# A change to a kernel

A Trainium2 kernel in raw Bass. Each change is traced through the code before it is run; then its result is given, and at the end why.

## The inputs

From the reference program:

~~~python
D_MODEL = 1024
BATCH = 1
SEQ = 256
DEPTH = 1
D_MIX = D_MODEL
ATTN_HEADS = 8
HEAD_DIM = 64
D_ATTN = ATTN_HEADS * HEAD_DIM
CONV_GROUPS = 8
D_CONV = D_MIX - D_ATTN
CONV_WIDTH = 3
IDX_HEADS = 8
IDX_DIM = 64
MAX_TOPK = 256
Q_BLOCK = 128
PEER_HEADS = 8
PEER_KEYS = 128
PEER_EXPERTS = PEER_KEYS * PEER_KEYS
PEER_HALF = 128
PEER_QDIM = 2 * PEER_HALF
PEER_TOPK = 16
EPS = 1e-6
SPLITS = [D_ATTN, D_ATTN, D_ATTN, D_CONV, D_CONV, D_CONV, IDX_HEADS * IDX_DIM, IDX_DIM, IDX_HEADS]
D_IN = sum(SPLITS)
GRID_W = 64
CTX_LEN = 256
RET_HEADS = 4
RET_DK = 256
RET_DV = 512
RET_CHUNK = 128
FOURIER_GROUPS = 4
FOURIER_DG = 256
D_FF = 2816
ROPE_BASE = 10000.0
N_MOD = 9
RET_QK = RET_HEADS * RET_DK
RET_V = RET_HEADS * RET_DV
FOURIER_W = FOURIER_GROUPS * FOURIER_DG
IN_COLS = 2 * RET_QK + 2 * RET_V + FOURIER_W + 2 * D_MODEL
_drawn_inputs = setup_inputs
def setup_inputs(seed=0):
    out = dict(first_inputs(seed))
    for name, value in second_inputs(seed + 1).items():
        if name != "x":
            out[name + "_2"] = value
    return out
def setup_inputs(seed=0):
    import zlib
    import numpy as np
    out = dict(_drawn_inputs(seed))
    spreads = {}
    factors = {'norm2_w': 3.5,
     'q_norm_w': 8.0,
     'k_norm_w': 8.0,
     'conv_b': 8.0,
     'attn_out_norm_w': 3.962,
     'conv_out_norm_w': 4.451,
     'c_ctx_2': 5.199,
     'b_ada_2': 3.814,
     'norm_ffn1_2': 8.0,
     'norm_mix_2': 8.0,
     'decay_bwd_2': 21.36,
     'ret_gn_w_2': 26.01,
     'norm_ffn2_2': 30.93,
     'norm_final_2': 7.905}
    for name, (base, spread) in spreads.items():
        noise = np.random.default_rng([zlib.crc32(name.encode()), seed]).standard_normal(out[name].shape)
        drawn = base * np.exp(spread * noise) if base else spread * noise
        out[name] = __import__('jax').numpy.asarray(drawn.astype(out[name].dtype))
    for name, factor in factors.items():
        out[name] = (out[name] * factor).astype(out[name].dtype)
    return out
~~~

## The kernel

This version passes the check below. Parts that the changes do not touch are left out, as marked.

~~~python
from contextlib import ExitStack
import numpy as np
import concourse.bass as bass
from concourse import mybir
ALU = mybir.AluOpType
ACT = mybir.ActivationFunctionType
F32 = mybir.dt.float32
F32R = mybir.dt.float32r
U32 = mybir.dt.uint32
AX_X = mybir.AxisListType.X
P = 128
D = 1024
KD = D // P
L = 256
NT = L // P
EPS = 1e-6
BANKS = 8
BANK = 512
HEADS, HD = 8, 64
ATT = HEADS * HD
KA = ATT // P
TOPK = L // 4
PH, PK, PSEL = 8, 128, 16
# ... lines 24 to 64 left out
def shape_constants():
# ... lines 66 to 79 left out
    row, col = (tok // 64).astype(np.float32), (tok % 64).astype(np.float32)
# ... lines 81 to 83 left out
    late = np.concatenate([decay, dft, rope, xi], 1)
# ... lines 85 to 120 left out
def program(nc, dram, out):
# ... lines 122 to 129 left out
    with ExitStack() as ctx:
        def sb(name, width, dt=F32):
            return ctx.enter_context(nc.sbuf_tensor(name, [P, width], dt))
# ... lines 133 to 136 left out
        def sem(name):
            if name not in sems:
                sems[name] = ctx.enter_context(nc.semaphore(name))
            return sems[name]
        psum = ctx.enter_context(nc.psum_tensor("psum", [P, BANKS, BANK], F32))
        ring, ring_r = twin("ring", RING * SLAB)
        x_t = sb("x_t", KD * L)[:].rearrange("p (k t) -> p k t", k=KD)
        h_words, h_words_r = twin("h_t", KD * L)
        h_t, h_lo = (t[:].rearrange("p (k t) -> p k t", k=KD) for t in (h_words, h_words_r))
        prm = sb("prm", PARAM_W)
        early = sb("early", EARLY_W)
        ones = sb("ones", P)
# ... lines 149 to 153 left out
        rstd = sb("rstd", L)
# ... lines 155 to 162 left out
        def param(name):
            at, w = PARAM_AT[name]
            return prm[:, at:at + w]
# ... lines 166 to 168 left out
        ident = const("ident")
        silu_v = silu[:, 0:24].rearrange("p (k s) -> p k s", s=3)
        scale_of = {}
# ... lines 172 to 197 left out
        sq1 = arena[:, G0 + 13064:G0 + 15112].rearrange("p (k t) -> p k t", k=KD)
# ... lines 199 to 229 left out
        stat = small[:, 2568:2584]
# ... lines 231 to 240 left out
        sq2 = small[:, 0:2048].rearrange("p (k t) -> p k t", k=KD)
# ... lines 242 to 281 left out
        group_done = sem("group_done")
        drained = {"act": sem("act_drained"), "dve": sem("dve_drained")}
# ... lines 284 to 286 left out
        groups, index, bank_of, done_at = [], {}, {}, {}
        cycle, at_bank, tenant = list(range(BANKS)), [0], {}
# ... lines 289 to 295 left out
        def emptied(name):
            _, who, count = groups[index[name]]
            return drained[who], count
        block = ctx.enter_context(nc.Block())
        @block.tensor
        def _(pe):
            def begin(name, who):
                bank = cycle[at_bank[0] % len(cycle)]
                at_bank[0] += 1
                if bank in tenant:
                    pe.wait_ge(*tenant[bank])
                count = 1 + sum(g[1] == who for g in groups)
                index[name] = len(groups)
                bank_of[name] = bank
                groups.append((name, who, count))
                tenant[bank] = (drained[who], count)
                return psum[:, bank, :]
            def end(ins):
                ins.then_inc(group_done, 1)
# ... lines 315 to 323 left out
            def release():
                slab_free[used[0] - 1] = (group_done, len(groups))
                while used[0] in early_used:
                    used[0] += 1
            def late_mod_row(m):
                n = late_mods[m]
                pe.wait_ge(landed[slots[n][0]], 16 * slots[n][1])
                row_of(m, ring[:, slots[n][0] * SLAB:(slots[n][0] + 1) * SLAB])
                slab_free[n] = (group_done, len(groups))
                early_used.add(n)
            def gap_mod_row(m):
                j, use = (m - GAP) % 4, (m - GAP) // 4
                pe.wait_ge(gap_landed[j], 16 * (use + 1))
# ... lines 337 to 342 stand in the diff
                for k in range(kb):
                    last = mm(o[:, 0:L], ones[:], sq[:, k, :], k == 0, k == kb - 1)
                end(last)
            turned = [0]
            def mod_turn(m):
                pe.wait_ge(*emptied(f"row{m}"))
                o = begin(f"mod{m}", "act")
                a, w = (0, 1) if MODS[m][0] == "w_ada" else (1, 2)
                for j in range(4):
                    last = mm(o[:, j * w:(j + 1) * w], mod_row_at(m)[:, j * P:(j + 1) * P], const("pick3")[:, a:a + w], True, True)
                end(last)
                turned[0] += 1
# ... lines 355 to 357 left out
            def row_of(m, slab):
                w = slab.rearrange("p (k n) -> p k n", k=KD)
                o = begin(f"row{m}", "act")
                for k in range(KD):
                    g = 32 * (k % 4)
                    last = mm(o[g:g + 32, 0:BANK], silu[:, 3 * k:3 * k + 32], w[:, k, :], k < 4, k >= 4)
# ... lines 364 to 376 left out
            def piece_end(ins, name=None):
                if name:
                    end(ins)
                    piece_of[name] = len(piece_read)
                    piece_read.append((group_done, len(groups)))
                else:
                    mid[0] += 1
                    ins.then_inc(piece_done, 1)
                    piece_read.append((piece_done, mid[0]))
                n = pieces[len(piece_read) - 1][0]
                if len(piece_read) == len(pieces) or pieces[len(piece_read)][0] != n:
                    assert used[0] == n
                    used[0] += 1
                    release()
            def three(o, w_hi, w_lo, a_hi, a_lo, first, last):
# ... lines 392 to 398 stand in the diff
                    for j in range(2):
                        for part in range(kb // KD):
                            (k0, k1, _, _), w_hi, w_lo = next_piece()
                            for k in range(k0, k1):
                                if k in need:
                                    pe.wait_ge(*need.pop(k))
                                last = three(o[:, j * L:(j + 1) * L], w_hi[:, k - k0, :], w_lo[:, k - k0, :],
# ... lines 406 to 411 stand in the diff
                    for part in range(4):
                        (k0, k1, _, _), w_hi, w_lo = next_piece()
                        for t in range(NT):
                            ts = slice(t * P, (t + 1) * P)
                            for k in range(k0, k1):
                                mm(o[t], h_hi[:, k, ts], w_hi[:, k - k0, :], k == 0, False)
                                mm(o[t], h_lo[:, k, ts], w_hi[:, k - k0, :], False, False)
                                last = mm(o[t], h_hi[:, k, ts], w_lo[:, k - k0, :], False, k == KD - 1)
                            if part == 3 and t < NT - 1:
                                end(last)
                        piece_end(last, f"{tag}{NT * i + NT - 1}" if part == 3 else None)
                    piece_of[f"{tag}{NT * i}"] = piece_of[f"{tag}{NT * i + 1}"]
            def norm_need(m):
# ... lines 425 to 431 stand in the diff
                        name = f"{tag}_{'ab'[half]}{i}"
                        o = begin(name, who)
                        for j in range(2):
                            _, w_hi, w_lo = next_piece()
                            for k in range(KD):
                                if k in need:
                                    pe.wait_ge(*need.pop(k))
# ... lines 439 to 446 stand in the diff
                        (k0, k1, _, _), w_hi, w_lo = next_piece()
                        if i == 0:
                            pe.wait_ge(sem("hid_split"), 11 * f + k1 // 2)
                        for k in range(k0, k1):
# ... lines 451 to 469 stand in the diff
            w = next_slab("w_idx", 0).rearrange("p (k n) -> p k n", k=KD)
            o = begin("ik", "act")
            for k in range(KD):
                last = mm(o[:, 0:L], w[:, k, 0:P], h_t[:, k, :], k == 0, k == KD - 1)
            end(last)
            o = begin("iw", "act")
            for t in range(NT):
                for k in range(KD):
                    last = mm(o[:, t * 8:t * 8 + 8], h_t[:, k, t * P:(t + 1) * P], w[:, k, P:P + 8], k == 0, k == KD - 1)
            end(last)
            release()
            pe.wait_ge(*emptied("ik"))
            for t in range(NT):
                for h in range(8):
                    r = 64 * (h % 2)
                    n = (t + 1) * P
                    o = begin(f"is{t}_{h}", "act")
                    end(mm(o[:, 0:n], iq_t[r:r + 64, h // 2, t * P:(t + 1) * P], ik_t[r:r + 64, 0:n], True, True))
            split_feature("q", 2, h1_hi, h_lo_1, "act")
            split_feature("k", 2, h1_hi, h_lo_1, "act")
# ... lines 490 to 513 left out
            for t in range(NT):
                pe.wait_ge(sem("probs"), t + 1)
                for i in range(2 * (t + 1)):
                    o = begin(f"pt{t}_{i}", "act")
                    for j in range(4):
                        h, s = divmod(4 * i + j, t + 1)
                        last = nc.tensor.transpose(o[:, j * P:(j + 1) * P], probs[t][:, h, s * P:(s + 1) * P], ident)
                    end(last)
# ... lines 522 to 524 left out
            for j in range(KA):
                o = begin(f"pv{j}", "act")
                for h in (2 * j, 2 * j + 1):
                    c = (h % 2) * L
                    last = mm(o[:, c:c + P], v_n[:, 0, j * P:(j + 1) * P], p_t0[:, h, :], True, True)
                    for s in range(2):
                        last = mm(o[:, c + P:c + L], v_n[:, s, j * P:(j + 1) * P], p_t1[:, h, s, :], s == 0, s == 1)
                end(last)
            mod_steps(8, 10)
# ... lines 534 to 541 stand in the diff
                split_feature("pq", 2, lambda k: h_hi_2[:, k, :], h_lo_2, "act", need=need, start=2 * i)
                need = None
                if i == 0:
                    pe.wait_ge(sem("subkeys"), 16)
                pe.wait_ge(*emptied(f"pq{2 * i + 1}"))
                for t in range(NT):
                    o = begin(f"ks{t}_{i}", "act")
                    for j in range(4):
                        hp = 4 * i + j
                        last = mm(o[:, j * P:(j + 1) * P], pq_t[:, hp, t * P:(t + 1) * P], subkeys[:, hp, :], True, True)
                    end(last)
            pe.wait_ge(sem("h_n2"), 1)
            for t in range(NT):
                for i in range(2):
                    o = begin(f"ht{t}_{i}", "act")
                    for j in range(4):
                        last = nc.tensor.transpose(o[:, j * P:(j + 1) * P], h_t[:, 4 * i + j, t * P:(t + 1) * P], ident)
                    end(last)
# ... lines 560 to 644 left out
            for n in range(BATCHES):
# ... lines 646 to 650 left out
                if b == 0:
                    for bank in sum_banks[t]:
                        pe.wait_ge(*tenant[bank])
                pe.wait_ge(sem("diag"), n + 1)
                for half, bank in enumerate(sum_banks[t]):
                    last = mm(psum[:, bank, :], diag[:, n % (GBUF // 2), :],
                              rows[BATCH * n % GBUF][:, D + half * BANK:D + (half + 1) * BANK], b == 0, b == PER_TILE - 1)
                last.then_inc(sem("row_free_pe"), 1)
                if b == PER_TILE - 1:
                    for bank in sum_banks[t]:
                        tenant[bank] = (sem("experts"), t + 1)
            assert next(ctx_chunks, "none") == "none" and taken_chunks == CTX_CHUNKS
            cycle[:] = range(BANKS)
            gap_mod_row(22)
# ... lines 665 to 677 stand in the diff
            split_feature("f", 4, h_hi_of, h_lo, "act")
            pe.wait_ge(*emptied("f3"))
            pe.wait_ge(sem("dft"), 16)
            for t in range(NT):
                for g in range(FG):
                    o = begin(f"z{t}_{g}", "act")
                    for k in range(2):
                        last = mm(o[:, 0:BANK], f_t[:, 2 * g + k, t * P:(t + 1) * P],
                                  dft[:, k, :, :].rearrange("p a c -> p (a c)"), k == 0, k == 1)
                    end(last)
            pe.wait_ge(*emptied("z1_3"))
            for i in range(4):
                o = begin(f"mx{i}", "dve")
                for j in range(2):
                    n = 0
                    for t in range(NT):
                        for a in range(2):
                            last = mm(o[:, j * L:(j + 1) * L], dft_z[:, t, i, a, j * P:(j + 1) * P], dft[:, t, a, :],
# ... lines 696 to 698 left out
            split_feature("pf", 4, lambda k: mixed_hi[:, k, :], mixed_lo, "dve",
                          need={k: emptied(f"mx{k // 2}") for k in range(0, KD, 2)})
# ... lines 701 to 705 left out
            def scores(h):
                for name, keys in (("sc", rk_t), ("cs", kc_t)):
# ... lines 708 to 712 left out
                    end(last)
            scores(0)
            for h in range(RH):
                for t in range(NT):
                    o = begin(f"o{h}_{t}", "dve")
                    for name, weights_, values in (("sc", sc_t, rv), ("cs", cs_t, vc)):
                        pe.wait_ge(*emptied(f"{name}{h}"))
                        for s in range(NT):
                            last = mm(o[:, 0:DV], weights_[h % 2][:, s, t * P:(t + 1) * P], values[:, s, h * DV:(h + 1) * DV],
                                      name == "sc" and s == 0, name == "cs" and s == 1)
                    end(last)
                if h + 1 < RH:
                    scores(h + 1)
                for t in range(NT):
                    pe.wait_ge(*emptied(f"o{h}_{t}"))
                    o = begin(f"ot{h}_{t}", "dve")
                    for j in range(4):
                        last = nc.tensor.transpose(o[:, j * P:(j + 1) * P], o_n[t][:, j * P:(j + 1) * P], ident)
                    end(last)
# ... lines 732 to 742 stand in the diff
            sp.dma_start(prm[:], dram["params"]).then_inc(sem("params"), 16)
            for n, (name, i, words) in enumerate(slabs):
                slot, _, replaced = slots[n]
                if slabs[n][:2] == ("peer_wq", 1):
                    sp.wait_ge(sem("y_mix"), 2 * KA)
# ... lines 748 to 755 left out
                if n == 1:
                    sp.dma_start(x_t.rearrange("p k t -> p (k t)"), dram["x"]).then_inc(sem("x_landed"), 16)
                    sp.dma_start(early[:], dram["early"]).then_inc(sem("early_landed"), 16)
                if n == second_at + SPLIT_RING - 1:
# ... lines 760 to 764 left out
                    for dst, at, w in ((late_decay, 0, LATE_DECAY), (rope, LATE_DECAY + LATE_DFT, LATE_ROPE),
                                       (late_xi, LATE_DECAY + LATE_DFT + LATE_ROPE, LATE_XI)):
                        s = "p m t i -> p (m t i)" if w == LATE_DECAY else "p a t -> p (a t)"
                        sp.dma_start(dst.rearrange(s), dram["late"][:, at:at + w]).then_inc(sem("late"), 16)
                    for j in range(2):
                        sp.wait_ge(group_done, index[f"row{GAP + j}"] + 1)
                        sp.dma_start(gap_slab[j], dram["w_ada_2"][MODS[GAP + 4 + j][1]]).then_inc(gap_landed[j], 16)
                    sp.wait_ge(group_done, index["row27"] + 1)
                    sp.dma_start(dft.rearrange("p k a c -> p (k a c)"),
                                 dram["late"][:, LATE_DECAY:LATE_DECAY + LATE_DFT]).then_inc(sem("dft"), 16)
            sp.wait_ge(sem("out_ready"), 1)
            sp.dma_start(out, h_t.rearrange("p k t -> p (k t)")).then_inc(sem("stored"), 16)
# ... lines 777 to 806 left out
        @block.scalar
        def _(act):
            taken, roots = [0], [0]
            def root(ap):
# ... lines 811 to 816 stand in the diff
                    i = hi_count[0]
                    hi_count[0] += 1
                    if i >= PIECES:
                        act.wait_ge(*piece_read[i - PIECES])
# ... lines 821 to 828 left out
            def take(name):
                _, who, count = groups[index[name]]
                if name in piece_of:
                    ahead(name)
                taken[0] += 1
                assert who == "act" and count == taken[0], (name, who, count, taken[0])
                act.wait_ge(group_done, index[name] + 1)
                return psum[:, bank_of[name], :]
            def drain(ins):
                ins.then_inc(drained["act"], 1)
            def flat(ap):
                return ap.rearrange("p a t -> p (a t)")
            def copy_out(name, dst, func=ACT.Copy, width=BANK, scale=1.0):
                drain(nc.scalar.activation(dst, take(name)[:, 0:width], func, scale=scale))
            def square(tag, dst, src, kb):
                nc.scalar.activation(flat(dst[:, 0:kb, :]), flat(src), ACT.Square).then_inc(sem("sq_" + tag), 1)
            def normed_hi(m, shift, hi):
                for k in range(KD):
                    act.wait_ge(sem("h_scaled"), KD * m + k + 1)
# ... lines 848 to 850 left out
            def mod_row_of(m):
                if 2 <= m < GAP:
                    act.wait_ge(group_done, index[f"mod{m - 2}"] + 1)
# ... lines 854 to 868 left out
            def norm_hi(tag, m, shift, names, sq=sq2, hi=h_hi, then=(), row=None):
                for k in range(KD):
                    if names:
                        name = names[k * len(names) // KD]
                        ahead(name)
                        act.wait_ge(*emptied(name))
# ... lines 875 to 883 stand in the diff
                h, a = divmod(n, 2)
                if n >= 2:
                    act.wait_ge(sem("decay_used"), n - 1)
                nc.scalar.activation(decay_tmp[:, a], late_decay[:, a].rearrange("p t i -> p (t i)"), ACT.Exp,
                                     scale=lg[:, 4 * a + h:4 * a + h + 1]).then_inc(sem("decay_exp"), 1)
            def xi_of(h):
# ... lines 890 to 893 left out
                for a in range(2):
                    last = nc.scalar.activation(xi[:, h % 2, a, :], late_xi[:, a, :], ACT.Exp,
                                                scale=lg[:, 4 * a + h:4 * a + h + 1])
                last.then_inc(sem("xi"), 1)
            def split_ff_act(tag, f, turns):
                for i in range(12):
                    if i < 11:
                        for m in turns[2 * i - 2:2 * i] if i else ():
                            mod_turned(m)
                        drain(nc.scalar.activation(flat(hid[:, 2 * i:2 * i + 2, :]), take(f"{tag}_a{i}"), ACT.Silu))
# ... lines 904 to 910 left out
                        act.wait_ge(*emptied(f"{tag}_b{i - 1}"))
                        nc.scalar.activation(flat(hid_hi[:, 2 * i - 2:2 * i, :]), flat(hid[:, 2 * i - 2:2 * i, :]),
                                             ACT.Copy).then_inc(sem("hid_hi"), 1)
            act.wait_ge(sem("params"), 16)
# ... lines 915 to 927 stand in the diff
            copy_out("ik", ik_t, width=L)
            copy_out("iw", iw.rearrange("p t h -> p (t h)"), width=16)
            for t in range(NT):
# ... lines 931 to 935 left out
            for a, tag in ((0, "q"), (1, "k")):
                for i in range(2):
                    o = take(f"{tag}{i}")
                    nc.scalar.activation(flat(raw[:, a, 2 * i:2 * i + 2, :]), o, ACT.Copy)
                    drain(nc.scalar.activation(flat(raw_sq[:, a, 2 * i:2 * i + 2, :]), o, ACT.Square))
            for i in range(2):
                copy_out(f"cc{i}", flat(gate_c[:, 2 * i:2 * i + 2, :]))
            for a in range(2):
                for i in range(2):
                    root(flat(raw_sq[:, a, 2 * i:2 * i + 2, :]))
# ... lines 946 to 950 left out
            for t in range(NT):
                act.wait_ge(sem("shifted"), t + 1)
                nc.scalar.activation(probs[t], probs[t], ACT.Exp, scale=ATT_SCALE).then_inc(sem("exped"), 1)
# ... lines 954 to 962 left out
            for j in range(KA):
                o = take(f"pv{j}")
                nc.scalar.activation(y_att[0:64, j, :], o[0:64, 0:L], ACT.Copy)
                drain(nc.scalar.activation(y_att[64:128, j, :], o[64:128, L:2 * L], ACT.Copy))
            mod_steps(8, 10)
            act.wait_ge(sem("y_mix"), KA)
            act.wait_ge(drained["act"], taken[0])
            square("att", sq1, y_att, KA)
            nc.scalar.activation(flat(h_hi_1[:, KA:KD, :]), flat(y_mix[:, KA:KD, :]), ACT.Copy).then_inc(sem("y_hi"), 1)
            root(rstd[:])
            for j in range(KA):
                act.wait_ge(sem("y_mix"), KA + j + 1)
# ... lines 975 to 988 left out
            def context():
# ... lines 990 to 994 left out
                for i in range(11):
# ... lines 996 to 998 left out
                    drain(nc.scalar.activation(flat(hid_c[:, 2 * i:2 * i + 2, :]), take(f"fc_a{i}"), ACT.Silu))
# ... lines 1000 to 1015 left out
            def gate_and_diagonal(n):
# ... lines 1017 to 1019 left out
                for s in (1, 0):
                    nc.scalar.activation(weights[:, n % 8, s:s + 1], gate[:, BATCH * n + s:BATCH * n + s + 1], ACT.Identity,
                                         scale=acts[:, n % 8, s:s + 1]).then_inc(sem("weights"), 1)
                act.wait_ge(sem("weights"), BATCH * (n + 1))
                act.wait_ge(sem("row_free_pe"), n + 1)
                nc.scalar.activation(diag[:, n % (GBUF // 2), :], ident, ACT.Identity,
                                     scale=weights[:, n % 8, 0:1]).then_inc(sem("diag"), 1)
            act.wait_ge(sem("lg"), 1)
            for a in range(2):
                for t in range(NT):
                    at = EARLY_AT["age"][0] + 2 * a + t
                    for h in range(RH):
                        c = (a * NT + t) * RH + h
                        last = nc.scalar.activation(fade[:, c:c + 1], early[:, at:at + 1], ACT.Exp,
                                                    scale=lg[:, 4 * a + h:4 * a + h + 1])
# ... lines 1035 to 1057 left out
            act.wait_ge(sem("late"), 48)
# ... lines 1059 to 1066 left out
            for t in range(NT):
                for g in range(FG):
                    o = take(f"z{t}_{g}")
                    nc.scalar.activation(dft_z[:, t, g, 0, :], o[:, 0:256], ACT.Copy)
                    drain(nc.scalar.activation(dft_z[:, t, g, 1, :], o[:, 256:512], ACT.Copy, scale=-1.0))
            for i in range(4):
                act.wait_ge(group_done, index[f"mx{i}"] + 1)
# ... lines 1074 to 1084 left out
            for h in range(RH):
                for t in range(NT):
                    root(stat[:, 8:9])
# ... lines 1088 to 1095 left out
                                     ACT.Copy).then_inc(sem("m_hi"), 1)
            norm_hi("x3", 4, mod2_v[:, 6, :, 0], [f"w2o{i}" for i in range(4)], row=29)
            split_ff_act("f2", 1, (29,))
            norm_hi("fin", None, None, [f"f2_y{i}" for i in range(8)])
# ... lines 1100 to 1106 stand in the diff
                steps[s.name] = steps.get(s.name, 0) + 1
                v.wait_ge(s, steps[s.name])
            lo_count = [first_pieces]
            def split_until(q):
# ... lines 1111 to 1119 left out
            def take(name):
                _, who, count = groups[index[name]]
                if name in piece_of:
                    ahead(name)
                taken[0] += 1
                assert who == "dve" and count == taken[0], (name, who, count, taken[0])
                v.wait_ge(group_done, index[name] + 1)
                return psum[:, bank_of[name], :]
            def drain(ins):
                step(ins, drained["dve"])
            def flat(ap):
                return ap.rearrange("p a t -> p (a t)")
            TT, TS, STT = nc.vector.tensor_tensor, nc.vector.tensor_scalar, nc.vector.scalar_tensor_tensor
# ... lines 1133 to 1142 stand in the diff
                step(TT(dst, src, rstd[:].unsqueeze(1).to_broadcast([P, KD, L]), ALU.mult))
                for k in range(KD):
                    last = TS(dst[:, k, :], dst[:, k, :], scale_of[tag][:, k:k + 1], shift[:, k:k + 1], ALU.mult, ALU.add)
                    if k < KD - 1:
                        last.then_inc(chain, 1)
                        steps[chain.name] += 1
                step(last, sem("h_" + tag))
            def rest(dst, src, hi, s):
# ... lines 1151 to 1164 stand in the diff
                        v.wait_ge(sem("h_hi"), KD * m + b + 1)
                        STT(lo[:, b, :], h_t[:, b, :], shift[:, b:b + 1], hi[:, b, :].bitcast(F32), ALU.add,
                            ALU.subtract).then_inc(sem("h_split"), 1)
                if lo is not h_lo:
                    v.wait_ge(sem("h_split"), KD * (m + 1))
                    for k in range(KD):
                        TS(h_t[:, k, :], h_t[:, k, :], shift[:, k:k + 1], None, ALU.add).then_inc(sem("h_whole"), 1)
                    v.wait_ge(sem("h_whole"), KD * (m + 1))
                    step(nc.vector.memset(stat[:, 0:1], 0.0), sem("h_" + tag))
            def decay(n):
# ... lines 1175 to 1180 left out
                else:
                    step(TT(decay_tmp[:, 1], decay_tmp[:, 1], mask, ALU.mult))
                    step(TT(flat(decay_t[:, h]), flat(decay_t[:, h]), decay_tmp[:, 1], ALU.add), sem("decay_used"))
            def fade_scores(h):
                v.wait_ge(sem("fade"), 1)
                v.wait_ge(sem("xi"), h + 1)
                for t in range(NT):
                    c = [(a * NT + t) * RH + h for a in range(2)]
                    step(TS(ctx_decay[:, h, t, :], xi[:, h % 2, 0, :], fade[:, c[0]:c[0] + 1], None, ALU.mult))
                    step(STT(ctx_decay[:, h, t, :], xi[:, h % 2, 1, :], fade[:, c[1]:c[1] + 1], ctx_decay[:, h, t, :],
                             ALU.mult, ALU.add), sem("ctx_decay") if t == NT - 1 else chain)
# ... lines 1192 to 1195 left out
            def split_ff_dve(tag, f, gate):
                for i in range(12):
# ... lines 1198 to 1202 left out
                    if i < 11:
# ... lines 1204 to 1206 left out
                        drain(TT(hb, hb, o, ALU.mult))
# ... lines 1208 to 1215 left out
                for i in range(8):
                    drain(STT(x_t[:, i, :], take(f"{tag}_y{i}")[:, 0:L], gate[:, i:i + 1], x_t[:, i, :],
# ... lines 1218 to 1222 left out
            def residual(names, dst, gate, per):
                n = 0
                for name in names:
                    o = take(name)
                    for j in range(per):
                        ins = STT(dst[:, n, :], o[:, j * L:(j + 1) * L], gate[:, n:n + 1], dst[:, n, :], ALU.mult, ALU.add)
# ... lines 1229 to 1231 left out
                    drain(ins)
            nc.vector.memset(silu[:, 24:56], 0.0).then_inc(sem("silu_pad"), 1)
            step(nc.vector.memset(ones[:], 1.0), sem("ones"))
            v.wait_ge(sem("params"), 16)
            step(STT(lg_z, param("decay"), -1.0, param("decay"), ALU.mult, ALU.max), sem("lg_abs"))
# ... lines 1237 to 1250 left out
            step(STT(lg, lg_s, -2.0, lg_e, ALU.mult, ALU.add), sem("lg"))
# ... lines 1252 to 1255 left out
            for t in range(NT):
# ... lines 1257 to 1259 left out
                for h in range(8):
                    v.wait_ge(*emptied(f"is{t}_{h}"))
                    if h == 0:
                        ins = TS(idx[:, t, 0:n], relu[:, (8 * t + h) % 4, 0:n], iw[:, t, 0:1], None, ALU.mult)
                    else:
                        ins = STT(idx[:, t, 0:n], relu[:, (8 * t + h) % 4, 0:n], iw[:, t, h:h + 1], idx[:, t, 0:n],
                                  ALU.mult, ALU.add)
                    step(ins, sem("relu_used"))
# ... lines 1268 to 1277 left out
            for a, tag, dst in ((0, "q", q_t), (1, "k", k_t)):
                for i in range(2):
                    rs = flat(raw_sq[:, a, 2 * i:2 * i + 2, :])
                    root(f"{tag}ss{i}", rs, BANK, HD)
                    step(STT(flat(dst[:, 2 * i:2 * i + 2, :]), flat(raw[:, a, 2 * i:2 * i + 2, :]),
                             param(f"{tag}_norm_w")[:, 0:1], rs, ALU.mult, ALU.mult), sem("qk_ready"))
            for i in range(2):
                o = take(f"cx{i}").rearrange("p (j t) -> p j t", j=2)
                v.wait_ge(*emptied(f"cc{i}"))
                drain(TT(padded[:, 2 * i:2 * i + 2, 2:2 + L], gate_c[:, 2 * i:2 * i + 2, :], o, ALU.mult))
# ... lines 1288 to 1293 left out
            for i in range(2):
                o = take(f"cb{i}")
                yc = flat(y_conv[:, 2 * i:2 * i + 2, :])
                drain(TT(yc, yc, o, ALU.mult))
            step(nc.vector.memset(stat[:, 0:1], 0.0), sem("y_conv"))
            def logits(t):
                n, per = (t + 1) * P, 4 // (t + 1)
                for i in range(2 * (t + 1)):
                    o = take(f"at{t}_{i}").rearrange("p (h s) -> p h s", h=per)
                    first = 4 * (i // 2) + i % 2
                    drain(TT(probs[t][:, first:first + 2 * per - 1:2, :], o,
# ... lines 1305 to 1333 left out
            def top16(rows_of):
# ... lines 1335 to 1340 left out
                for n, stage in enumerate(stages):
                    for r, row in enumerate(rows_of):
                        if n:
                            v.wait_ge(chain, mark[r])
                        stage(*row).then_inc(chain, 1)
                        steps[chain.name] = mark[r] = steps.get(chain.name, 0) + 1
                v.wait_ge(chain, steps[chain.name])
            def choose_experts(t):
# ... lines 1349 to 1352 left out
                hi = half_i.rearrange("p (a n) -> p a n", a=2)
                hid_ = half_id.rearrange("p (a n) -> p a n", a=2)
                two = [P, 2, PSEL, PSEL]
                for g in range(PH // 2):
# ... lines 1357 to 1361 left out
                    step(TT(combo.rearrange("p h (i j) -> p h i j", i=PSEL),
                            tv[:, hs, 0, :].unsqueeze(3).to_broadcast(two), tv[:, hs, 1, :].unsqueeze(2).to_broadcast(two),
                            ALU.add), sem("combined"))
# ... lines 1365 to 1392 left out
            def expert_residual(t):
                for i in range(2):
                    o = take(f"yt{t}_{i}")
                    for j in range(4):
                        k = 4 * i + j
                        xs = x_t[:, k, t * P:(t + 1) * P]
                        ins = STT(xs, o[:, j * P:(j + 1) * P], mod1[:, 40 + k:41 + k], xs, ALU.mult, ALU.add)
                        if j < 3:
                            step(ins)
                    drain(ins)
            def context():
# ... lines 1404 to 1413 left out
                for i in range(11):
# ... lines 1415 to 1418 left out
                    drain(TT(hb, hb, o, ALU.mult))
                for i in range(8):
                    yield done_at[f"fc_y{i}"] + 1
                    drain(STT(ctx_t[:, i, :], take(f"fc_y{i}")[:, 0:L], half_gate["ctx1"][:, i:i + 1], ctx_t[:, i, :],
# ... lines 1423 to 1441 left out
            def sum_batch(n):
                t, b = divmod(n, PER_TILE)
                v.wait_ge(sem("weights"), BATCH * n + 1)
                STT(y_of[t], rows[(BATCH * n + 1) % GBUF][:, D:2 * D], weights[:, n % 8, 1:2], y_of[t],
                    ALU.mult, ALU.add).then_inc(sem("row_free_dve"), 1)
# ... lines 1447 to 1450 left out
            for n in range(BATCHES):
# ... lines 1452 to 1463 left out
                if b == PER_TILE - 1:
                    v.wait_ge(sem("row_free_pe"), GBUF // 2 + n + 1)
                    for half, bank in enumerate(sum_banks[t]):
                        y = y_of[t][:, half * BANK:(half + 1) * BANK]
                        step(TT(y, y, psum[:, bank, :], ALU.add), sem("experts") if half else chain)
# ... lines 1469 to 1471 left out
            step(nc.vector.memset(stat[:, 0:1], 0.0), sem("experts_added"))
            split_until(first_pieces + PIECES - 1)
            split_modulated("x1", 2, param("norm_ffn1_2"), mod2_v[:, 1, :, 0], mod2_v[:, 0, :, 0])
            v.wait_ge(sem("late"), 48)
# ... lines 1476 to 1478 left out
            for i in range(4):
                o = take(f"mx{i}")
                v.wait_ge(sem("mixed_hi"), i + 1)
                drain(TT(flat(mixed_lo[:, 2 * i:2 * i + 2, :]), o, flat(mixed_hi[:, 2 * i:2 * i + 2, :]).bitcast(F32),
                         ALU.subtract))
            v.wait_ge(*emptied("gf3"))
            for i in range(4):
                drain(TT(flat(m_t[:, 2 * i:2 * i + 2, :]), flat(sig[:, 2 * i:2 * i + 2, :]), take(f"pf{i}"), ALU.mult))
# ... lines 1487 to 1489 left out
            for tag, dst, scale in (("rq", rq_t, DK ** -0.5), ("rk", rk_t, 1.0)):
                for h in range(RH):
# ... lines 1492 to 1494 left out
                    drain(STT(rope_tmp, o, scale, sin, ALU.mult, ALU.mult))
# ... lines 1496 to 1500 left out
            def split_gated(h):
                v.wait_ge(sem("rg_hi"), h + 1)
                blocks = slice(4 * h, 4 * h + 4)
# ... lines 1504 to 1506 left out
            def decay_scores(h):
                drain(TT(flat(sc_t[h % 2]), take(f"sc{h}"), flat(decay_t[:, h]), ALU.mult))
                drain(TT(flat(cs_t[h % 2]), take(f"cs{h}"), flat(ctx_decay[:, h]), ALU.mult))
            decay_scores(0)
            for h in range(RH):
                for t in range(NT):
# ... lines 1513 to 1517 left out
                    drain(TS(o_n[t], o, stat[:, 6:7], stat[:, 8:9], ALU.subtract, ALU.mult))
# ... lines 1519 to 1522 left out
                for t in range(NT):
                    o = take(f"ot{h}_{t}")
                    for j in range(4):
                        k = 4 * h + j
                        g = rg_t[:, k, t * P:(t + 1) * P]
                        ins = STT(g, o[:, j * P:(j + 1) * P], param("ret_gn_w_2")[:, k:k + 1], g, ALU.mult, ALU.mult)
                        if j < 3:
                            step(ins)
                    drain(ins)
                step(nc.vector.memset(stat[:, 9:10], 0.0), sem("turned"))
            split_gated(RH - 1)
            v.wait_ge(*emptied("ga3"))
            def split_merged(i):
                v.wait_ge(sem("m_hi"), i + 1)
                two = slice(2 * i, 2 * i + 2)
                rest(flat(m_lo[:, two, :]), flat(m_t[:, two, :]), flat(mixed_hi[:, two, :]), "m_split")
            for i in range(4):
                s = flat(sig[:, 2 * i:2 * i + 2, :])
                m = flat(m_t[:, 2 * i:2 * i + 2, :])
                drain(TT(s, s, take(f"pr{i}"), ALU.mult))
                step(TT(m, m, s, ALU.add), sem("merged"))
                if i:
                    split_merged(i - 1)
            split_merged(3)
# ... lines 1547 to 1555 stand in the diff
    k, n = w.shape
    return np.ascontiguousarray(w.reshape(k // P, P, n // width, width).transpose(2, 1, 0, 3)).reshape(
        n // width, P, k // P * width)
def _columns(vec):
# ... lines 1560 to 1562 left out
def _ffn_pairs(w13):
    w = np.asarray(w13)[0]
    w = w.reshape(D, 2, FF // 256, 256).transpose(0, 2, 1, 3).reshape(D, 2 * FF)
    return _tiles(w, 512)
def _pairs_apart(w):
    return w.reshape(D, RH, DK // 2, 2).transpose(0, 1, 3, 2).reshape(D, RH * DK)
def kernel(**inputs):
# ... lines 1570 to 1572 left out
    early, late = shape_constants()
# ... lines 1574 to 1612 left out
~~~

## The check

Each version is built for the chip and then run in the instruction-level simulator with its race detector on. The run must end, and the outputs must be finite and agree with the reference within bounds. A version can fail by a data race, a semaphore race, a deadlock, NaN or inf, wrong values, a read of memory that it has not written, or a refusal by the build. The simulator fills memory that was never written with NaN and refuses most reads of bytes that still belong to an earlier tile. The race detector takes semaphore waits and drains, with what follows from them, as order. Queue order serves between TensorE's matmuls and transposes, except in the row-tile case below; on another engine it does not order a compute instruction's write after an earlier compute instruction's read, whatever the distance. It also counts as data races, when nothing orders them, two engines on one PSUM bank and 32-partition quadrant, reads included; two matmuls from different row tiles of one tiling mode into one bank and quadrant; and two Pool instructions in which different Q7 cores both read or both write the same 16 partitions, the cores being counted from each operand's start partition. A wait on an engine's compute instruction covers its earlier compute instructions. Most reads of SBUF or PSUM bytes last written under another tensor's name are refused, padding included.

## Change 1, to the kernel above

~~~diff
--- before.py
+++ after.py
@@ -337,6 +337,36 @@
                 row_of(m, gap_slab[j])
             def mm(o, a, b, first, last):
                 return nc.tensor.matmul(o, a, b, start=first, stop=last)
+            def hold():
+                bank = cycle[at_bank[0] % len(cycle)]
+                at_bank[0] += 1
+                if bank in tenant:
+                    pe.wait_ge(*tenant[bank])
+                return bank
+            def settle(name, who, bank, ins, freed=None):
+                index[name], bank_of[name] = len(groups), bank
+                groups.append((name, who, 1 + sum(g[1] == who for g in groups)))
+                tenant[bank] = freed or (drained[who], groups[-1][2])
+                end(ins)
+            sums_at = {}
+            def token_sums(tag, blocks, sq=sq2):
+                if tag not in sums_at:
+                    sums_at[tag] = hold()
+                o = psum[:, sums_at[tag], :]
+                for k in blocks:
+                    pe.wait_ge(sem("sq_" + tag), k + 1)
+                    for t in range(NT):
+                        last = mm(o[:, t:t + 1], sq[:, k, t * P:(t + 1) * P], ones[:, 0:1], k == t == 0, k == KD - 1 and t == NT - 1)
+                if KD - 1 in blocks:
+                    settle("ss_" + tag, "dve", sums_at[tag], last)
+            spread = [0]
+            def spread_root(tag, freed):
+                bank = hold()
+                spread[0] += 1
+                for t in range(NT):
+                    pe.wait_ge(sem("root_diag"), NT * (spread[0] - 1) + t + 1)
+                    last = mm(psum[:, bank, t * P:(t + 1) * P], ones[:], rstd[:, t * P:(t + 1) * P], True, True)
+                settle("rs_" + tag, "norm", bank, last, freed)
             def squares(tag, sq, kb):
                 pe.wait_ge(sem("sq_" + tag), 1)
                 o = begin("ss_" + tag, "dve")
@@ -392,7 +422,7 @@
                 mm(o, w_hi, a_hi, first, False)
                 mm(o, w_hi, a_lo, False, False)
                 return mm(o, w_lo, a_hi, False, last)
-            def split_feature(tag, count, hi, lo, who, kb=KD, need=None, start=0):
+            def split_feature(tag, count, hi, lo, who, kb=KD, need=None, start=0, after=None, m=0, sq=sq2, row=None):
                 need = need or {}
                 for n in range(start, start + count):
                     o = begin(f"{tag}{n}", who)
@@ -406,6 +436,13 @@
                                              hi(k), lo[:, k, :], k == 0, k == kb - 1)
                             ends = j == 1 and part == kb // KD - 1
                             piece_end(last, f"{tag}{n}" if ends else None)
+                    if after and n:
+                        token_sums(after, [2 * n - 2, 2 * n - 1], sq)
+                if after:
+                    token_sums(after, [KD - 2, KD - 1], sq)
+                    if row:
+                        late_mod_row(row)
+                    spread_root(after, (sem("h_scaled"), KD * (m + 1)))
             def split_token(tag, count, h_hi, h_lo):
                 for i in range(count):
                     o = [begin(f"{tag}{NT * i + t}", "act") for t in range(NT)]
@@ -425,7 +462,7 @@
                 return {k: (sem("h_split"), KD * m + k + 1) for k in range(KD)}
             def h_hi_of(k):
                 return h_hi[:, k, :]
-            def split_feed_forward(tag, m, f, turns=()):
+            def split_feed_forward(tag, m, f, after, turns=(), row=None):
                 need = norm_need(m)
                 for i in range(11):
                     for half, who in ((0, "act"), (1, "dve")):
@@ -439,8 +476,8 @@
                                 last = three(o[:, j * L:(j + 1) * L], w_hi[:, k, :], w_lo[:, k, :], h_hi[:, k, :],
                                              h_lo[:, k, :], k == 0, k == KD - 1)
                             piece_end(last, name if j else None)
-                    for m in turns[2 * i:2 * i + 2]:
-                        mod_turn(m)
+                    for late in turns[2 * i:2 * i + 2]:
+                        mod_turn(late)
                 for i in range(8):
                     o = begin(f"{tag}_y{i}", "dve")
                     for part in range(3):
@@ -451,19 +488,20 @@
                             last = three(o[:, 0:L], w_hi[:, k - k0, :], w_lo[:, k - k0, :], hid_hi[:, k, :],
                                          hid_lo[:, k, :], k == 0, k == KF - 1)
                         piece_end(last, f"{tag}_y{i}" if part == 2 else None)
-            def squares_by_block(tag, sq=sq2):
-                o = begin("ss_" + tag, "dve")
-                for k in range(KD):
-                    pe.wait_ge(sem("sq_" + tag), k + 1)
-                    last = mm(o[:, 0:L], ones[:], sq[:, k, :], k == 0, k == KD - 1)
-                end(last)
+                    if i:
+                        token_sums(after, [i - 1])
+                token_sums(after, [KD - 1])
+                if row:
+                    late_mod_row(row)
+                spread_root(after, (sem("h_scaled"), KD * (m + 2)))
             pe.wait_ge(sem("ones"), 1)
             pe.wait_ge(sem("silu_c"), 2)
             pe.wait_ge(sem("silu_pad"), 1)
             mod_row_of(0)
             pe.wait_ge(sem("early_landed"), 16)
             mod_steps(1, 4)
-            squares("n1", sq1, KD)
+            token_sums("n1", range(KD), sq1)
+            spread_root("n1", (sem("h_scaled"), KD))
             h1_hi = lambda k: h_hi_1[:, k, :]
             split_feature("iq", 2, h1_hi, h_lo_1, "act", need=norm_need(0))
             pe.wait_ge(sem("h_n1"), 1)
@@ -534,8 +572,8 @@
             squares("att", sq1, KA)
             mod_steps(10, 13)
             split_feature("wo", 4, lambda k: h_hi_1[:, k, :], y_mix_lo, "dve",
-                          need={k: (sem("y_split"), (k + 2) if k < KA else 1) for k in range(KD)})
-            squares_by_block("n2", sq1)
+                          need={k: (sem("y_split"), (k + 2) if k < KA else 1) for k in range(KD)},
+                          after="n2", m=1, sq=sq1)
             mod_steps(13, 15)
             need = norm_need(1)
             for i in range(4):
@@ -665,13 +703,12 @@
             expert_turn(1)
             gap_mod_row(23)
             mod_turn(22)
-            squares_by_block("x1")
+            token_sums("x1", range(KD))
             mod_turn(23)
+            spread_root("x1", (sem("h_scaled"), 3 * KD))
             for m in range(24, 28):
                 gap_mod_row(m)
-            split_feed_forward("f1", 2, 0, turns=(24, 25, 26, 27))
-            squares_by_block("x2")
-            late_mod_row(28)
+            split_feed_forward("f1", 2, 0, "x2", (24, 25, 26, 27), 28)
             split_feature("gf", 1, h_hi_of, h_lo, "act", need=norm_need(3))
             mod_turn(28)
             split_feature("gf", 3, h_hi_of, h_lo, "act", start=1)
@@ -732,11 +769,8 @@
             split_feature("pr", 4, lambda k: rg_hi[:, k % 4 // 2, k // 4, k % 2, :], rg_lo, "dve", kb=16,
                           need={4 * h: (sem("rg_split"), h + 1) for h in range(RH)})
             split_feature("w2o", 4, lambda k: mixed_hi[:, k, :], m_lo, "dve",
-                          need={2 * i: (sem("m_split"), i + 1) for i in range(4)})
-            squares_by_block("x3")
-            late_mod_row(29)
-            split_feed_forward("f2", 4, 1, turns=(29,))
-            squares_by_block("fin")
+                          need={2 * i: (sem("m_split"), i + 1) for i in range(4)}, after="x3", m=4, row=29)
+            split_feed_forward("f2", 4, 1, "fin", (29,))
             assert used[0] == len(slabs)
         @block.sync
         def _(sp):
@@ -811,6 +845,12 @@
                 roots[0] += 1
                 act.wait_ge(sem("root_in"), roots[0])
                 nc.scalar.activation(ap, ap, ACT.Sqrt).then_inc(sem("root_out"), 1)
+            def root_diagonals():
+                roots[0] += 1
+                act.wait_ge(sem("root_in"), roots[0])
+                for t in range(NT):
+                    nc.scalar.activation(rstd[:, t * P:(t + 1) * P], ident, ACT.Sqrt,
+                                         scale=stat[:, 10 + t:11 + t]).then_inc(sem("root_diag"), 1)
             hi_count = [0]
             def split_until(q):
                 while hi_count[0] <= q:
@@ -875,9 +915,9 @@
                     nc.scalar.activation(sq[:, k, :], x_t[:, k, :], ACT.Square).then_inc(sem("sq_" + tag), 1)
                 for turn in then:
                     mod_turned(turn)
-                root(rstd[:])
                 if row:
                     mod_row_of(row)
+                root_diagonals()
                 if m is not None:
                     normed_hi(m, shift, hi)
             def decay_exp(n):
@@ -915,13 +955,14 @@
             nc.scalar.activation(silu_v[:, :, 0], param("c"), ACT.Silu).then_inc(sem("silu_c"), 1)
             nc.scalar.activation(silu_v[:, :, 1:3], param("c2").rearrange("p (k s) -> p k s", s=2), ACT.Silu).then_inc(sem("silu_c"), 1)
             act.wait_ge(sem("x_landed"), 16)
-            square("n1", sq1, x_t, KD)
+            for k in range(KD):
+                nc.scalar.activation(sq1[:, k, :], x_t[:, k, :], ACT.Square).then_inc(sem("sq_n1"), 1)
             act.wait_ge(sem("lg_abs"), 1)
             nc.scalar.activation(lg_e, lg_z, ACT.Exp, scale=-1.0).then_inc(sem("lg_exp"), 1)
             mod_steps(0, 3, False)
             split_until(PIECES - 1)
             mod_steps(3, 4)
-            root(rstd[:])
+            root_diagonals()
             normed_hi(0, mod1[:, 0:8], h_hi_1)
             for i in range(2):
                 copy_out(f"iq{i}", flat(iq_t[:, 2 * i:2 * i + 2, :]))
@@ -1100,7 +1141,7 @@
             assert taken[0] == sum(g[1] == "act" for g in groups)
         @block.vector
         def _(v):
-            taken, steps, roots = [0], {}, [0]
+            taken, steps, roots, outs = [0], {}, [0], [0]
             chain = sem("dve_step")
             def step(ins, s=chain):
                 ins.then_inc(s, 1)
@@ -1133,10 +1174,19 @@
             def rooted(dst):
                 roots[0] += 1
                 step(nc.vector.reciprocal(dst, dst), sem("root_in"))
-                v.wait_ge(sem("root_out"), roots[0])
+                outs[0] += 1
+                v.wait_ge(sem("root_out"), outs[0])
             def root(name, dst, width, n):
                 drain(TS(dst, take(name)[:, 0:width], 1.0 / n, EPS, ALU.mult, ALU.add))
                 rooted(dst)
+            def root_in(tag):
+                two = stat[:, 10:12]
+                drain(TS(two, take("ss_" + tag)[:, 0:NT], 1.0 / D, EPS, ALU.mult, ALU.add))
+                roots[0] += 1
+                step(nc.vector.reciprocal(two, two), sem("root_in"))
+            def root_spread(tag):
+                v.wait_ge(group_done, index["rs_" + tag] + 1)
+                return psum[:, bank_of["rs_" + tag], 0:L]
             def modulated(tag, src, dst, weight, scale, shift):
                 step(STT(scale_of[tag], scale, 1.0, weight, ALU.add, ALU.mult))
                 root("ss_" + tag, rstd[:], L, D)
@@ -1151,14 +1201,15 @@
                 step(TT(dst, src, hi.bitcast(F32), ALU.subtract), sem(s))
             def split_modulated(tag, m, weight, scale, shift, hi=h_hi, lo=h_lo, late=None):
                 if late:
-                    root("ss_" + tag, rstd[:], L, D)
+                    root_in(tag)
                     late()
                 step(STT(scale_of[tag], scale, 1.0, weight, ALU.add, ALU.mult))
                 if not late:
-                    root("ss_" + tag, rstd[:], L, D)
+                    root_in(tag)
+                rs = root_spread(tag)
                 for k in range(KD + 2):
                     if k < KD:
-                        STT(h_t[:, k, :], x_t[:, k, :], scale_of[tag][:, k:k + 1], rstd[:], ALU.mult,
+                        STT(h_t[:, k, :], x_t[:, k, :], scale_of[tag][:, k:k + 1], rs, ALU.mult,
                             ALU.mult).then_inc(sem("h_scaled"), 1)
                     if k >= 2:
                         b = k - 2
@@ -1547,9 +1598,10 @@
             residual([f"w2o{i}" for i in range(4)], x_t, mod2_v[:, 5, :, 0], 2)
             split_modulated("x3", 4, param("norm_ffn2_2"), mod2_v[:, 7, :, 0], mod2_v[:, 6, :, 0])
             split_ff_dve("f2", 1, half_gate["x3"])
-            root("ss_fin", rstd[:], L, D)
+            root_in("fin")
+            rs = root_spread("fin")
             for k in range(KD):
-                step(STT(h_t[:, k, :], x_t[:, k, :], param("norm_final_2")[:, k:k + 1], rstd[:], ALU.mult, ALU.mult),
+                step(STT(h_t[:, k, :], x_t[:, k, :], param("norm_final_2")[:, k:k + 1], rs, ALU.mult, ALU.mult),
                      sem("out_ready") if k == KD - 1 else chain)
             assert taken[0] == sum(g[1] == "dve" for g in groups)
 def _tiles(w, width):
~~~

### Trace

1. Hunks in order.
   - PE gains `hold`, `settle`, `token_sums` and `spread_root` (banks from `cycle`, semaphores `sq_*`, `root_diag`, `group_done`).
   - `split_feature` gains `after, m, sq, row`. `split_feed_forward` gains `after` and `row`, and its inner loop variable becomes `late`.
   - `squares_by_block` goes. n1, n2, x1, x2, x3 and fin use the new pair.
   - ACT gains `root_diagonals`, writing diagonals into `rstd` from `ident` and `stat[:, 10:12]`. `mod_row_of(row)` moves ahead of the root. n1 squares go block by block.
   - DVE gains `outs`, `root_in` and `root_spread`. The scaling STTs read PSUM in place of `rstd`.

2. Arithmetic of `token_sums`. `mm(o[:, t:t + 1], sq[:, k, t * P:(t + 1) * P], ones[:, 0:1], k == t == 0, ...)` has a [128 features, 128 tokens] stationary operand and one moving column, so token sums land in column t, one token per partition. Does column 1 lack a start? At k=0, t=0 the start clears the bits of the whole bank. At k=0, t=1 the bit of column 1 is clear, so the product overwrites. From k=1 both columns add. The Trainium skill's PSUM page states exactly this: the first matmul clears the bank's bits, and a matmul without the flag overwrites where the bit is clear. By the same page the stop flag, set only on the last matmul, has no observable effect on hardware. All operands start at partition 0 with K=M=128, so no row-tile conflict arises.

3. Arithmetic of the root. `root_in` makes 1/(sum/1024+eps) in two [P,1] columns. ACT computes `Sqrt(ident * scale)`: 0 off the diagonal, the reciprocal root on it. `mm(psum[:, bank, t*P:(t+1)*P], ones[:], rstd[...], True, True)` sums each column over partitions, giving that token's value on all 128 partitions. The second start clears bits, not data, so columns 0:128 survive. Columns 0:256 are all written before `root_spread` reads `0:L`.

4. Does the open bank get reused before it settles? `hold` advances `at_bank` but leaves the old tenant.
   - f1: hold in bank b after y1. y2 to y7 take b+1 to b+6, then ss settles. row28 takes b+7, and the spread hold takes b again, waiting on `tenant[b]`, the DVE drain of ss. That drain precedes `root_diag` anyway, so nothing circular.
   - wo: hold after wo1, then wo2 and wo3 only, then settle.
   - w2o is alike, with row29 after settling.
   - x1 and n1 hold and settle in one call.

   Eight intervening begins never happen.

5. Group numbering. `settle` sets `index[name] = len(groups)`, appends, then increments `group_done`. All calls come after `piece_end`, so no other group is open. The DVE order is residual takes wo0..wo3, then ss_n2; likewise y0..y7, then ss. That matches `count == taken[0]`. Groups of "norm" carry neither an act nor a dve count, and the final asserts count only those two. `drained["norm"]` is never looked up, since `freed` is given in every spread.

6. The freeing counts of the spread bank. n1: KD=8. n2 with m=1: 16. x1: 24. f1 with m=2: KD*4=32 for x2. x3 with m=4: 40. `h_scaled` increments eight per `split_modulated`, on DVE only. fin asks for 48, which never arrives (five norms give 40). Is it ever waited on? It is only stored in `tenant`, and no begin follows fin, so no wait meets it. The renamed `late` keeps m intact for this sum: with the old loop name f1 would have ended with m=27.

7. Deadlock on the early sums in wo. After wo1 PE waits for `sq_n2 >= 1` and `>= 2`. ACT for k=0,1 runs `ahead("wo0")`, then waits for the drain of wo0, whose matmuls are finished. `ahead` is left out; `split_until` waits on `piece_read[i - PIECES]`. Its reach cannot be read, but as called for a finished group nothing printed makes it need wo2. After wo2, blocks 2 and 3 need wo1 only. After wo3, blocks 4,5 need wo2, and 6,7 need wo3 itself, already issued. In f1, after y1 block 0 needs y0; after y4, block 3 needs y3; the final call, block 7, needs y7. Each is behind PE.

8. Deadlock around the rows. x2 on PE: ss, `late_mod_row(28)`, `spread_root`. ACT: squares, `mod_row_of(28)`, `root_diagonals`. Both put the row first, so PE does not wait for a diagonal behind an unissued row. x3 with row 29 is the same. x1: PE issues `mod_turn(23)` before `spread_root`, and ACT performs its `then` turns before the diagonals. n2: `mod_steps(13, 15)` now stands after the spread on PE. ACT's matching calls are left out; they could not precede the n2 squares formerly, since PE then needed those squares first. Whether a `then` is passed there is unprinted.

9. The counters. ACT's `roots` advances in `root` and `root_diagonals`; DVE's in `rooted` and `root_in`. Both wait and increment on `root_in` in the same sequence. `root_out` is raised only by `root`, and `outs` counts only `rooted`, so a later statistic root does not wait for missing increments. `root_diag` for spread s is waited at 2(s-1)+1 and 2(s-1)+2, from ACT only. `sq_n1` now rises eight times, matching k+1 up to 8.

10. Is `rstd` raced? ACT writes it after `root_in`, which follows every earlier DVE access. PE reads after `root_diag`. The next DVE writer, such as the ss_att TS, follows `v.wait_ge(group_done, index["rs_n1"] + 1)`. The next ACT diagonal comes after a later DVE `root_in`, itself behind that wait. The chain holds through fin.

11. `stat[:, 10:12]`: `stat` has 16 columns, so the slice fits. TS and reciprocal are separated by the waits in `drain` and `step`. ACT's read is followed by `root_diag`, PE, and DVE's group wait before the next write. Other uses of columns 10 and 11 are not printed; DVE ones would be ordered.

12. First read of `ident` on ACT: does anything cover its load? The n1 `root_in` follows ss_n1 on PE, which follows `pe.wait_ge(sem("early_landed"), 16)`; ACT also waited on params. Either home is covered. `ones` is waited on by PE at its start.

13. Moving `mod_row_of(28)` ahead of the root drops a wait on `root_in` before its write. ACT has by then waited on `emptied("f1_y7")`, covering DVE's earlier work, and on the row group, which covers PE's square reads. Nothing printed is exposed.

14. Operand rules. The STT has x_t in SBUF, a pointer scalar, and one PSUM tensor, within the one-PSUM-input limit. ACT reads and writes SBUF with a [P,1] scale. DVE's eight reads of the spread bank are guarded by `h_scaled` against the next PE write; ACT does not touch that bank while the spread holds it.

15. Weighing: no fault was found. The riskiest new access is the repeated DVE read of the spread bank, closed by `settle("rs_" + tag, "norm", bank, last, freed)` with the h_scaled counts of step 6. Residual doubt lies in the left-out `ahead` and the n2 ACT ordering. The forecast is a pass.

Verdict before the run: it passes the check (chance of passing: 85 in 100).

### Result

The version passed the check.

## Why change 1 passed

A near version deadlocked:

~~~text
DeadlockException: Deadlock detected!
simulate(): machine quiescent with 8 timeline(s) still parked — deadlock:
  Core 0: PE waits for DVE, DVE waits for ACT, ACT waits for PE.
  The program has branches, so an instruction said to be still to come may never run.
  Core 0: PE is stuck at I-5338 (EventSemaphore, just before kernel.py:339): h_scaled (Sem127) is 32 and must be >= 232. DVE I-16390 (TensorScalarPtr, kernel.py:1212) would add 1, but comes 309 instructions after I-15832, where DVE is stuck; 7 more instructions would add to it.
[cut]
~~~

From that version to this one:

~~~diff
--- before.py
+++ after.py
@@ -477,6 +477,6 @@
                                              h_lo[:, k, :], k == 0, k == KD - 1)
                             piece_end(last, name if j else None)
-                    for m in turns[2 * i:2 * i + 2]:
-                        mod_turn(m)
+                    for late in turns[2 * i:2 * i + 2]:
+                        mod_turn(late)
                 for i in range(8):
                     o = begin(f"{tag}_y{i}", "dve")
~~~

`spread_root` only records a release: `settle` stores `(sem("h_scaled"), KD * (m + 2))` in `tenant`, and PE waits on it when a later group takes the bank. A wrong count therefore fails late and far from where it is formed, which makes `m` at the end of `split_feed_forward` the easiest thing to break.

The line that protects it is `for late in turns[2 * i:2 * i + 2]:`. With `m` = 2 kept from the call, f1 asks for 8 × 4 = 32. That is the value after four norms (n1, n2, x1, x2), so the bank frees once DVE has scaled all eight x2 blocks.

The near version wrote `for m in turns[...]`, a Python rebinding. With turns 24 to 27, `m` ends at 27 and the count becomes 8 × 29 = 232. The message shows exactly this: `h_scaled (Sem127) is 32 and must be >= 232`. One pending DVE instruction and seven more could bring it only to 40, so the wait can never be met; DVE waits for ACT and ACT for PE.

The rule comes from the code: the release count of a bank that a later group takes must be a value the semaphore reaches before that use. In f2 the passing version stores 48 against 40 increments, but no later group takes that bank. The near version was not run on a chip.

The trace in hindsight. The forecast was right. Step 6 decided it: it computed 32 for x2 and named `m=27` under the old loop name, without carrying it on to 8 × 29 = 232.

Step 5 is false in "All calls come after `piece_end`": the n1 calls follow `mod_steps(1, 4)`, before the first `split_feature`; the x1 sums follow `mod_turn(22)` and its spread follows `mod_turn(23)`. Its numbering conclusion still stands.

Steps 7 and 8 rested on left-out lines: the body of `ahead`, and the ACT order around n2's `mod_steps(13, 15)`. The pass settles both for the simulator: neither deadlocks.

To carry over. When a change derives a semaphore release count from a function argument, check that no loop inside the function rebinds that name, and compare the count with the increments made before the bank's next use.
